# A change to a kernel

A Trainium2 kernel in raw Bass. Each change is traced through the code before it is run; then its result is given, and at the end why.

## The inputs

From the reference program:

~~~python
D_MODEL = 1024
BATCH = 1
SEQ = 512
DEPTH = 2
N_EVEN = (DEPTH + 1) // 2
N_ODD = DEPTH // 2
EPS = 1e-6
D_FF = 2816
N_MEM = 256
XA_HEADS = 4
XA_HEAD_DIM = D_MODEL // XA_HEADS
A_HEADS = 8
A_HEAD_DIM = 64
A_WIDTH = A_HEADS * A_HEAD_DIM
KV_RANK = 256
IDX_HEADS = 8
IDX_DIM = 64
TOPK_MAX = 256
Q_BLOCK = 128
B_WIDTH = D_MODEL - A_WIDTH
B_BLOCKS = 8
B_BLOCK_DIM = B_WIDTH // B_BLOCKS
CONV_W = 4
LRU_C = 8.0
EVEN_SPLITS = (A_WIDTH, KV_RANK, IDX_HEADS * IDX_DIM, IDX_DIM, IDX_HEADS, B_WIDTH, B_WIDTH)
EVEN_IN = sum(EVEN_SPLITS)
GLA_HEADS = 4
GLA_DK = D_MODEL // 2
GLA_DV = D_MODEL
GLA_DKH = GLA_DK // GLA_HEADS
GLA_DVH = GLA_DV // GLA_HEADS
GLA_GATE_RANK = 16
GLA_TAU = 16.0
GLA_CHUNK = 64
ODD_SPLITS = (GLA_DK, GLA_DK, GLA_DV, GLA_GATE_RANK, GLA_DV)
ODD_IN = sum(ODD_SPLITS)
N_FFN1_PRE, N_FFN1_POST, N_MIX_PRE, N_MIX_POST, N_XA_PRE, N_XA_POST, N_MEM_NORM, N_FFN2_PRE, N_FFN2_POST = range(9)
N_NORMS = 9
~~~

The reference program's inputs, by name, type and shape:

~~~text
x: float32 [1, 512, 1024]
mem: float32 [1, 256, 1024]
norms: float32 [2, 9, 1024]
ffn_w_gu: float32 [2, 2, 1024, 5632]
ffn_w_down: float32 [2, 2, 2816, 1024]
xa_w_q: float32 [2, 1024, 1024]
xa_w_kv: float32 [2, 1024, 2048]
xa_w_o: float32 [2, 1024, 1024]
ev_w_in: float32 [1, 1024, 2376]
ev_kv_norm: float32 [1, 256]
ev_w_uk: float32 [1, 256, 512]
ev_w_uv: float32 [1, 256, 512]
ev_conv_w: float32 [1, 4, 512]
ev_conv_b: float32 [1, 512]
ev_w_ra: float32 [1, 8, 64, 64]
ev_b_ra: float32 [1, 8, 64]
ev_w_ri: float32 [1, 8, 64, 64]
ev_b_ri: float32 [1, 8, 64]
ev_lam: float32 [1, 512]
ev_w_out: float32 [1, 1024, 1024]
od_w_in: float32 [1, 1024, 3088]
od_w_g2: float32 [1, 16, 512]
od_b_g: float32 [1, 512]
od_head_norm: float32 [1, 256]
od_w_out: float32 [1, 1024, 1024]
~~~

## The kernel

This version passes the check below. Parts that the changes do not touch are left out, as marked.

~~~python
import math
import numpy as np
import concourse.bass as bass
from concourse import mybir
from contextlib import ExitStack
DM, SEQ, NMEM = 1024, 512, 256
DFF = 2816
P = 128
KT = DM // P
TT = SEQ // P
FT = DFF // P
MT = NMEM // P
EPS = 1e-6
UB = 8
UW = UB * P
# ... lines 16 to 28 left out
PLAIN = 2
SEVEN = FT - PLAIN
# ... lines 31 to 43 left out
UNITS = {
    "ffn": [("gate_up", 2 * FT), ("down", len(DOWN))],
# ... lines 46 to 64 left out
def trunk(nc, parts, x, mem, wstream, cols, gains, post_gains, mem_gains, head_gain, w_ra, w_ri, w_g2, out):
    f32, f32r = mybir.dt.float32, mybir.dt.float32r
    ALU, ACT, AX = mybir.AluOpType, mybir.ActivationFunctionType, mybir.AxisListType
    U, NU = unit_starts(parts)
    NP = len(parts)
    ctx = ExitStack()
    with ctx:
# ... lines 72 to 89 left out
        with ExitStack() as early:
            early.enter_context(nc.sbuf_tensor("x_upper", [P, KT, SEQ], f32r))
            w_late_x = early.enter_context(nc.sbuf_tensor("w_late_x", [P, 2, UW], f32r))
        x_both = sb("x_both", [P, 2, KT, SEQ], f32r)
        x_hi, x_lo = x_both[:, 0, :, :], x_both[:, 1, :, :]
        w_raw = sb("w_raw", [P, 2, UW])
        w_hi = sb("w_hi", [P, SLOTS, UW], f32r)
        w_lo = sb("w_lo", [P, SLOTS, UW], f32r)
# ... lines 98 to 106 left out
        with ExitStack() as own:
# ... lines 108 to 112 left out
            w_raw_odd = part_sb("w_raw_odd", [P, 2, UW])
        with ExitStack() as own:
            w_late = [own.enter_context(nc.sbuf_tensor(f"w_late{n}", [P, 2, UW], f32r)) for n in range(LATE)]
        with ExitStack() as own:
# ... lines 117 to 122 left out
            w_late_c = [part_sb("w_late_c0", [P, 2, UW], f32r)]
# ... lines 124 to 136 left out
            w_late_c += [part_sb(f"w_late_c{n}", [P, 2, UW], f32r) for n in range(1, LATE)]
# ... lines 138 to 192 left out
        w_hi_ready = sem("w_hi_ready")
        w_ready = sem("w_ready")
# ... lines 195 to 284 left out
        for i, (kind, _, _) in enumerate(parts):
            for seg, k in UNITS[kind]:
                for q in range(k):
                    u = U[i, seg] + q
                    KIND.append(kind)
                    if seg == "gate_up" and q >= 2 * PLAIN:
# ... lines 291 to 309 left out
        for i, (kind, _, _) in enumerate(parts):
            for seg, k in UNITS[kind]:
                for q in range(k):
# ... lines 313 to 317 left out
                    if seg == "gate_up" and q >= 2 * PLAIN:
# ... lines 319 to 378 left out
        def split_hi(act, v):
# ... lines 380 to 382 left out
            nc.scalar.activation(weights(v)[0], raw(v), ACT.Copy).then_inc(w_hi_ready, 1)
        def split_lo(dve, v):
            dve.wait_ge(w_hi_ready, v + 1)
            wh, wl = weights(v)
            nc.vector.tensor_tensor(wl, raw(v), wh.bitcast(f32), ALU.subtract).then_inc(w_ready, 1)
# ... lines 388 to 397 left out
        def half_slots(i, first, n):
            s, c = (SLOT[U[i, "gate_up"]] + first // 2) % SLOTS, first % 2 * SEQ
            return w_hi[:, s, c:c + n * SEQ], w_lo[:, s, c:c + n * SEQ]
        def pair_raw(par):
            return (w_raw if par == 0 else w_raw_odd)[:, :, :].rearrange("p a b -> p (a b)")
        def sums(par):
            return f[:, 2 * par:2 * par + 2, :].rearrange("p a b -> p (a b)")
        def pair_count(it, par, per, base):
            return it * (2 * per) + (per * par + base)
# ... lines 407 to 415 left out
        def pair_in(i, it, par, n):
            u = U[i, "gate_up"] + 2 * PLAIN + 2 * par + n
            return it * 16 + (RAW_COUNT[u] - PLAIN // 2) * 16
# ... lines 419 to 425 left out
        SEVENS = [nffn[i] * SEVEN - PLAIN for i in range(NP)]
# ... lines 427 to 430 left out
        def unit_tile(pe, v, like, dst, xh, xl):
            pe.wait_ge(w_ready, v + 1)
# ... lines 433 to 512 left out
        def _(sp):
# ... lines 514 to 521 left out
            for i, (kind, _, _) in enumerate(parts):
                for seg, k in UNITS[kind]:
                    for u in range(max(2, U[i, seg]), U[i, seg] + k):
                        if seg == "down":
                            at = DOWN[u - U[i, seg]]
                            if at == ("block", 1, 0):
                                sp.wait_ge(w_free, U[i, "gate_up"] + 2 * PLAIN + 2)
# ... lines 529 to 531 left out
                            elif at == ("row", 1, BT):
                                sp.wait_ge(w_free, U[i, seg] - 2 + 3)
                                for k in range(BU):
                                    if k == 1:
                                        sp.wait_ge(prod, 5 * (SEVENS[i] + FT))
                                    sp.dma_start(AT22[k], block_rows(i, FT // 2 + BU + k)).then_inc(block_in[1], 16)
                            elif at == ("row", 0, BT):
                                sp.wait_ge(w_ready, U[i, seg] + DOWN.index(("block", 7, BU - 1)) + 1)
# ... lines 540 to 543 left out
                        if RAW[u] >= 2 and u < U[i, seg] + 2 * PLAIN + 4:
                            sp.wait_ge(w_free, U[i, seg] + 3)
                        else:
                            sp.wait_ge(w_ready, RAW_BEFORE[u] + 1)
# ... lines 548 to 557 left out
        def _(pool):
# ... lines 559 to 565 left out
            def even(i):
                count = [0]
                def link(ins):
                    count[0] += 1
                    ins.then_inc(e["pool_link"], 1)
                    pool.wait_ge(e["pool_link"], count[0])
                nc.gpsimd.memset(e_bd[:, :, :, :], 0.0).then_inc(e["bd0"], 1)
                nc.gpsimd.memset(e_xb[:, :, 0:CONV - 1], 0.0).then_inc(e["pad"], 1)
                link(nc.gpsimd.memset(e_tri[:, :], 0.0))
                nc.gpsimd.affine_select(out=e_tri[:, :], in_=e_tri[:, :], compare_op=ALU.is_ge, fill=MASKED, base=0,
                                        pattern=[[-1, P]], channel_multiplier=1).then_inc(e["tri"], 1)
                def fill(b):
                    pool.wait_ge(e["acc"], IH * b)
                    diag = e_sc[:, b - 1, b * P:(b + 1) * P]
                    nc.gpsimd.affine_select(out=diag, in_=diag, compare_op=ALU.is_ge, fill=NOT_CAUSAL, base=0,
                                            pattern=[[-1, P]], channel_multiplier=1).then_inc(e["filled"], 1)
                def conv(c):
                    pool.wait_ge(p_free, PT0[i, "x_b"] + c + 3)
                    w0 = COLS["conv_w"] + c * CONV
                    b0 = COLS["conv_b"] + c
                    for k in range(CONV):
                        if k == 0:
                            link(nc.gpsimd.tensor_scalar(e_xc[:, c, :], e_xb[:, c, 0:SEQ], col[:, w0:w0 + 1],
                                                         col[:, b0:b0 + 1], ALU.mult, ALU.add))
                        else:
                            link(nc.gpsimd.tensor_tensor(tmp[:, 3, :], e_xb[:, c, k:k + SEQ],
                                                         col[:, w0 + k:w0 + k + 1].to_broadcast([P, SEQ]), ALU.mult))
                            ins = nc.gpsimd.tensor_tensor(e_xc[:, c, :], e_xc[:, c, :], tmp[:, 3, :], ALU.add)
                            if k < CONV - 1:
                                link(ins)
                            else:
                                ins.then_inc(e["conv"], 1)
                fill(1)
                conv(0)
                conv(1)
                fill(2)
                conv(2)
                conv(3)
                def lower(v):
                    pool.wait_ge(w_hi_ready, v + 1)
                    pool.wait_ge(w_ready, v)
                    wh, wl = weights(v)
                    nc.gpsimd.tensor_tensor(wl, raw(v), wh.bitcast(f32), ALU.subtract).then_inc(w_ready, 1)
                for v in range(U[i, "x_b"] + 3 + AHEAD, U[i, "q"] + 1 + AHEAD):
                    lower(v)
                    if v == U[i, "x_b"] + 3 + AHEAD:
                        fill(3)
                for c in range(LRUT):
                    T, R, Z = f_r[:, c, :], tmp[:, c, :], e_t[:, c % 2, :]
                    pool.wait_ge(e["sig"], LRUT + c + 1)
                    nc.gpsimd.tensor_tensor(e_xc[:, c, :], e_xc[:, c, :], f_i[:, c, :], ALU.mult).then_inc(e["t2"], 1)
                    pool.wait_ge(e["tanh"], c + 1)
                    link(nc.gpsimd.tensor_scalar(R, R, 0.5, 0.5, ALU.mult, ALU.add))
                    link(nc.gpsimd.tensor_tensor(Z, T, R, ALU.mult))
                    link(nc.gpsimd.tensor_tensor(Z, Z, R, ALU.add))
                    link(nc.gpsimd.tensor_scalar(Z, Z, -1.0, 2.0, ALU.mult, ALU.add))
                    link(nc.gpsimd.tensor_tensor(R, R, Z, ALU.mult))
                    pool.wait_ge(e["t2"], c + 1)
                    nc.gpsimd.tensor_scalar(f_i[:, c, :], R, 2.0, -1.0, ALU.mult, ALU.add).then_inc(e["bv"], 1)
                    if c < 2:
                        lower(U[i, "q"] + 1 + c + AHEAD)
                def poly(c):
                    G, Z = e_gate[:, c, :], e_t[:, c % 2, :]
                    pool.wait_ge(p_free, PT0[i, "gate"] + c + 3)
                    if c >= 2:
                        pool.wait_ge(e["gelu"], c - 1)
                    link(nc.gpsimd.tensor_tensor(Z, G, G, ALU.mult))
                    link(nc.gpsimd.tensor_scalar(Z, Z, 0.044715, 1.0, ALU.mult, ALU.add))
                    nc.gpsimd.tensor_tensor(Z, Z, G, ALU.mult).then_inc(e["poly"], 1)
                poly(0)
                poly(1)
                for c in range(LRUT):
                    pool.wait_ge(e["sqrt"], c + 1)
                    link(nc.gpsimd.tensor_tensor(tmp[:, c, :], e_root[c], tmp[:, c, :], ALU.mult))
                    nc.gpsimd.tensor_tensor(e_xc[:, c, :], tmp[:, c, :], e_xc[:, c, :], ALU.mult)\
                        .then_inc(e["prod"], 1)
# ... lines 642 to 648 stand in the diff
                    pool.wait_ge(u_add, pair_count(it, par, 1, s0 + 1))
                    k5 = tmp[:, 0:1, :]
                    nc.gpsimd.tensor_tensor(act_tile(it, par)[:, 1:2, :], k5[:, :, 0:HB], k5[:, :, HB:SEQ], ALU.add)\
                        .then_inc(u_sum, 1)
# ... lines 653 to 662 stand in the diff
                pool.wait_ge(gs["keep"], 1)
                nc.gpsimd.memset(g_keep[:, :].rearrange("p (c t) -> p c t", t=P)[:, :, 0:1], 0.0)\
                    .then_inc(gs["keep"], 1)
                nc.gpsimd.memset(g_mask[:, :], 1.0).then_inc(gs["mask"], 1)
                pool.wait_ge(gs["mask"], 1)
                nc.gpsimd.affine_select(out=g_mask[:, :], in_=g_mask[:, :], compare_op=ALU.is_ge, fill=0.0, base=0,
                                        pattern=[[1, P]], channel_multiplier=-1).then_inc(gs["mask"], 1)
                nc.gpsimd.memset(g_att[:, :, :], 0.0).then_inc(gs["zero"], 1)
            for i in range(NP):
                if i > 0 and parts[i][0] in ("even", "gla"):
                    pool.wait_ge(h_ready, TT * i)
                if parts[i][0] == "ffn":
                    ffn(i)
                elif parts[i][0] == "even":
                    even(i)
                elif parts[i][0] == "gla":
                    gla(i)
        @block.scalar
        def _(act):
            nc.scalar.dma_start(gain_row, gains[0:1, :]).then_inc(row_in, 16)
            nc.scalar.dma_start(col[:, :], cols).then_inc(cols_in, 16)
            act.sem_inc(p_free, 2)
            def post_square(i, hf, t):
                u0, nu = OUT[i]
                if t < TT - 1:
                    act.wait_ge(o_full, (TT - 1) * (2 * i + hf) + t + 1)
                elif parts[i][0] == "ffn":
                    act.wait_ge(w_free, u0 + (len(DOWN) if hf else DOWN_FIRST) + 2)
                else:
                    act.wait_ge(w_free, u0 + nu * (hf + 1) + 2)
                if TT * 2 * i + TT * hf + t > 0:
                    act.wait_ge(o_sq, TT * (2 * i + hf) + t)
                at = 24 + 4 * hf + t
                nc.scalar.activation(tmp[:, 0, :], out_bank(i, hf, t), ACT.Square,
                                     scale=(2.0 if parts[i][0] == "ffn" else 1.0) / 32,
                                     accum_out=stat[:, i + 1, at:at + 1]).then_inc(o_sq, 1)
            def post(i, t):
                post_square(i - 1, 1, t)
                post_mean(i, t)
            def post_mean(i, t):
                if feeds_selection(i):
                    act.wait_ge(full_ssq, TT * (i - 1) + t + 1)
                    bias = eps[:, 1:2]
                else:
                    act.wait_ge(half_ssq, sum(not feeds_selection(k) for k in range(1, i + 1)))
                    act.wait_ge(o_sq, TT * (2 * i - 1) + t + 1)
                    bias = stat[:, i, t:t + 1]
                nc.scalar.activation(stat[:, i, 4 + t:5 + t], stat[:, i, 28 + t:29 + t], ACT.Sqrt,
                                     bias=bias).then_inc(post_root, 1)
            def next_gain(i):
                nc.scalar.dma_start(gain_bc[:, :], gains[i + 1:i + 2, :].to_broadcast([P, DM])).then_inc(gain_in, 16)
            def norm(i):
                if i == 0:
                    act.preload_act_table(ACT.Sqrt)
                    act.wait_ge(consts, 5)
                def square(t):
                    if i > 0:
                        act.wait_ge(h_ready, TT * (i - 1) + t + 1)
                    else:
                        act.wait_ge(x_in[t], 16)
                    if i + t > 0:
                        act.wait_ge(h_sq, TT * i + t)
                    nc.scalar.activation(tmp[:, 0:2, :].rearrange("p a b -> p (a b)"), h[:, t, :], ACT.Square,
                                         scale=1.0 / 32, accum_out=stat[:, i, 12 + t:13 + t]).then_inc(h_sq, 1)
                    act.wait_ge(h_sq, TT * i + t + 1)
                    nc.scalar.activation(stat[:, i, 16 + t:17 + t], stat[:, i, 12 + t:13 + t], ACT.Sqrt,
                                         bias=eps[:, 0:1]).then_inc(pre_root, 1)
                def upper(t):
                    for b in range(2):
                        act.wait_ge(xT_ready, 2 * TT * i + 2 * t + b + 1)
                        nc.scalar.activation(x_hi[:, 4 * b:4 * b + 4, t * P:(t + 1) * P],
                                             turn_bank(i, t, b).rearrange("p (k c) -> p k c", k=4),
                                             ACT.Copy).then_inc(x_hi_ready, 1)
# ... lines 736 to 806 left out
            def ffn(i):
                n0, u0, s0, d0 = nffn[i] * FT, U[i, "gate_up"], SEVENS[i], U[i, "down"]
# ... lines 809 to 817 left out
                def plain_upper(it, par):
                    act.wait_ge(w_in[2 * par + 1], pair_in(i, it, par, 0))
                    nc.scalar.activation(half_slots(i, 0, 2)[0], pair_raw(par)[:, UW:2 * UW], ACT.Copy)\
                        .then_inc(w_hi_ready, 1)
                def sum_upper(it, par, n, place=None):
                    S = sums(par) if place is None else place
                    act.wait_ge(s_sum, pair_count(it, par, 3, 3 * s0 + 2 + n))
                    nc.scalar.activation(half_slots(i, 2 + 2 * n, 2)[0], S[:, n * UW:(n + 1) * UW], ACT.Copy)\
                        .then_inc(s_hi_ready, 1)
                def last_upper(par):
                    nc.scalar.activation(half_slots(i, 6, 1)[0], pair_raw(par)[:, SEQ:UW], ACT.Copy)\
                        .then_inc(w_hi_ready, 1)
                def keep(it, par, place, src, n):
                    act.wait_ge(prod, pair_count(it, par, 5, 5 * s0 + (1, 2, 3, 4)[n]))
                    if n < 2:
                        act.wait_ge(g_sum, pair_count(it, par, 2, 2 * s0 + 1 + n))
                    else:
                        act.wait_ge(gu_free, n0 + PLAIN + 2)
                        act.wait_ge(u_sum, pair_count(it, par, 1, s0 + 2))
                    nc.scalar.activation(place, bank(SETS[par][src]), ACT.Copy).then_inc(kept, 1)
                def pair_silu(it, par):
                    act.wait_ge(g_fold, pair_count(it, par, 1, s0 + 1))
                    nc.scalar.activation(g_both, g_both, ACT.Silu).then_inc(silu_ready, 1)
                def period(it, par):
                    nxt = (it + par, 1 - par)
                    keep(it, par, K1, 0, 0)
                    act.wait_ge(w_free, pair_count(it, par, 2, u0 + 3))
                    plain_upper(*nxt)
                    keep(it, par, K2, 0, 1)
                    keep(it, par, K5, 1, 2)
                    sum_upper(*nxt, 0)
                    keep(it, par, K3, 0, 3)
                    act.wait_ge(prod, pair_count(it, par, 5, 5 * s0 + 5))
                    sum_upper(*nxt, 1)
                    act.wait_ge(w_free, pair_count(it, par, 2, u0 + 4))
                    last_upper(1 - par)
                    pair_silu(it, par)
                first = (PLAIN // 2, 0)
# ... lines 856 to 869 left out
                with act.Fori(PLAIN // 2, FT // 2 - 1) as it:
                    period(it, 0)
                    period(it, 1)
                period(FT // 2 - 1, 0)
                it, par = FT // 2 - 1, 1
                act.wait_ge(gu_free, n0 + BT + 2)
                act.wait_ge(s_ready, pair_count(it, 0, 2, 2 * s0 + 2))
# ... lines 877 to 879 left out
                split_hi(act, d0)
                keep(it, par, K2, 0, 1)
                keep(it, par, K5, 1, 2)
                split_hi(act, d0 + 1)
                keep(it, par, K3, 0, 3)
                act.wait_ge(prod, 5 * (s0 + FT))
                split_hi(act, d0 + 2)
                pair_silu(it, par)
                act.wait_ge(w_free, d0 + 2)
                act.wait_ge(gu_free, n0 + 2 * BT + 2)
                form_upper(i, 2)
                split_hi(act, d0 + 3)
# ... lines 892 to 898 left out
            def down_upper(i, p):
# ... lines 900 to 909 left out
                nc.scalar.activation(weights(v)[0].rearrange("p (a b) -> p a b", b=HB), T_PLACE[n][k],
                                     ACT.Copy).then_inc(w_hi_ready, 1)
            def down(i):
                d0, n0 = U[i, "down"], nffn[i] * FT
                act.preload_act_table(ACT.Sqrt)
                act.wait_ge(w_free, d0 + 2)
                act.wait_ge(a_sum, 4 * nffn[i] + A_SUMS[5])
                form_upper(i, 5)
                for p in range(len(DOWN)):
# ... lines 919 to 921 left out
                    elif p == 6:
                        act.wait_ge(w_free, d0 + DOWN.index(("block", 2, BU - 1)) + 3)
# ... lines 924 to 951 left out
                    for q in SPLITS.get(p, ()):
                        if q < len(DOWN):
                            down_upper(i, q)
                        elif d0 + q < NU:
                            split_hi(act, d0 + q)
# ... lines 957 to 1315 left out
        def _(dve):
# ... lines 1317 to 1349 left out
            def norm(i):
# ... lines 1351 to 1369 left out
                def lower(t):
                    for b in range(2):
                        dve.wait_ge(x_hi_ready, 2 * TT * i + 2 * t + b + 1)
                        xh = x_hi[:, 4 * b:4 * b + 4, t * P:(t + 1) * P]
                        nc.vector.tensor_tensor(x_lo[:, 4 * b:4 * b + 4, t * P:(t + 1) * P],
                                                turn_bank(i, t, b).rearrange("p (k c) -> p k c", k=4),
                                                xh.bitcast(f32), ALU.subtract).then_inc(x_ready, 1)
# ... lines 1377 to 1401 left out
                    scale(0)
                    keys(1)
                    scale(1)
                    update(i, 3)
                    keys(2)
                    scale(2)
                    keys(3)
                    keys(4)
                    lower(0)
                    scale(3)
                    keys(5)
                    keys(6)
                    lower(1)
                    keys(7)
                    lower(2)
                    keys(8)
                    keys(9)
                    return lower
                else:
                    post(i, 0)
                    update(i, 0)
                    scale(0)
                    post(i, 1)
                    update(i, 1)
                    scale(1)
                    lower(0)
                    lower(1)
                    post(i, 2)
                    update(i, 2)
                    post(i, 3)
                    update(i, 3)
                    scale(2)
                    scale(3)
                    lower(2)
                    lower(3)
            def last_update():
                for t in range(TT - 1):
                    post(NP, t)
                    update(NP, t)
                post(NP, TT - 1)
                update(NP, TT - 1, slice(0, SEQ))
                update(NP, TT - 1, slice(SEQ, 2 * SEQ))
            def ffn(i):
                n0, u0, s0, d0 = nffn[i] * FT, U[i, "gate_up"], SEVENS[i], U[i, "down"]
                def t_form(n, a, op, b):
                    dve.wait_ge(t_sum, 4 * nffn[i] + n) if n else dve.wait_ge(xf_ready, 2 * TT * (nffn[i] + 1))
                    nc.vector.tensor_tensor(xf_block(n), a, b, op).then_inc(t_sum, 1)
                def t_lower(n):
                    dve.wait_ge(t_hi_ready, 4 * nffn[i] + n + 1)
                    nc.vector.tensor_tensor(by_tile(t_lo, n), xf_tiles(n), by_tile(t_hi, n).bitcast(f32), ALU.subtract)\
                        .then_inc(t_ready, 1)
                def mul(j):
                    dve.wait_ge(silu_ready, n0 + j + 1)
                    nc.vector.tensor_tensor(act_raw[:, j, :], bank(2 * (j % 2) + 1), tmp[:, j % 2, :], ALU.mult)\
                        .then_inc(gu_free, 1)
                def first_sums(it, par, place=None):
                    R, S = pair_raw(par), sums(par) if place is None else place
                    for n in range(2):
                        dve.wait_ge(w_in[2 * par + 1 - n], pair_in(i, it, par, n))
                    nc.vector.tensor_tensor(S[:, SEQ:3 * SEQ].rearrange("p (a b) -> p a b", a=2),
                                            R[:, 0:SEQ].rearrange("p (a b) -> p a b", a=1).to_broadcast([P, 2, SEQ]),
                                            R[:, SEQ:3 * SEQ].rearrange("p (a b) -> p a b", a=2), ALU.subtract)\
                        .then_inc(s_sum, 1)
                def second_sum(it, par, place=None):
                    R, S = pair_raw(par), sums(par) if place is None else place
                    dve.wait_ge(s_sum, pair_count(it, par, 3, 3 * s0 + 1))
                    nc.vector.tensor_tensor(S[:, 0:SEQ], R[:, UW:UW + SEQ], S[:, SEQ:2 * SEQ], ALU.subtract)\
                        .then_inc(s_sum, 1)
                def third_sum(it, par, place=None):
                    R, S = pair_raw(par), sums(par) if place is None else place
                    dve.wait_ge(s_sum, pair_count(it, par, 3, 3 * s0 + 2))
                    nc.vector.tensor_tensor(S[:, 3 * SEQ:4 * SEQ], R[:, UW + SEQ:2 * UW], S[:, 0:SEQ], ALU.subtract)\
# ... lines 1474 to 1479 stand in the diff
                def sum_lower(it, par, n, place=None):
                    S = sums(par) if place is None else place
                    dve.wait_ge(s_hi_ready, pair_count(it, par, 2, 2 * s0 + 1 + n))
                    wh, wl = half_slots(i, 2 + 2 * n, 2)
                    nc.vector.tensor_tensor(wl, S[:, n * UW:(n + 1) * UW], wh.bitcast(f32), ALU.subtract)\
                        .then_inc(s_ready, 1)
                def last_lower(it, par):
                    dve.wait_ge(w_hi_ready, pair_count(it, par, 2, u0 + 2))
                    wh, wl = half_slots(i, 6, 1)
                    nc.vector.tensor_tensor(wl, pair_raw(par)[:, SEQ:UW], wh.bitcast(f32), ALU.subtract)\
                        .then_inc(w_ready, 1)
                def gate_first(it, par):
                    dve.wait_ge(kept, pair_count(it, par, 4, 4 * s0 + 1))
                    dve.wait_ge(w_free, pair_count(it, par, 2, u0 + 3))
                    dve.wait_ge(gu_free, pair_count(it, par, 1, n0 + 2))
                    nc.vector.tensor_tensor(g_parts[:, 0, :], bank(SETS[par][2]), K1, ALU.add).then_inc(g_sum, 1)
                def gate_second(it, par):
                    dve.wait_ge(prod, pair_count(it, par, 5, 5 * s0 + 5))
                    nc.vector.tensor_tensor(g_parts[:, 1, :], bank(SETS[par][1]), K2, ALU.add).then_inc(g_sum, 1)
                def up_first(it, par):
                    dve.wait_ge(w_free, pair_count(it, par, 2, u0 + 4))
                    b = SETS[par][0]
                    nc.vector.tensor_reduce(act_tile(it, par)[:, 0, :], bank(b).rearrange("p (a c) -> p c a", a=2),
                                            AX.X, ALU.add).then_inc(u_first, 1)
                def pair_product(it, par):
                    up_first(it, par)
                    pair_mul(it, par)
                def pair_mul(it, par):
                    dve.wait_ge(silu_ready, pair_count(it, par, 1, n0 + 1))
                    dve.wait_ge(u_sum, pair_count(it, par, 1, s0 + 3))
                    dve.wait_ge(u_first, pair_count(it, par, 1, s0 + 1))
                    tile = act_tile(it, par)
                    nc.vector.tensor_tensor(tile, tile, g_both, ALU.mult).then_inc(gu_free, 1)
                def period(it, par, front):
                    nxt = (it + par, 1 - par)
                    front()
                    first_sums(*nxt)
                    second_sum(*nxt)
                    gate_first(it, par)
                    third_sum(*nxt)
                    plain_lower(*nxt)
# ... lines 1521 to 1527 stand in the diff
                    second_sum(*first, first_place)
                    third_sum(*first, first_place)
                if i > 0:
                    weight_sums()
                t_form(0, xf_part(0, 1), ALU.subtract, xf_part(0, 0))
                t_form(1, xf_part(1, 1), ALU.add, xf_part(0, 1))
                t_form(2, xf_part(1, 1), ALU.add, xf_part(0, 0))
                t_form(3, xf_part(1, 0), ALU.subtract, xf_part(1, 1))
                if i == 0:
                    weight_sums()
                plain_lower(*first)
                mul(0)
                t_lower(2)
                t_lower(0)
                sum_lower(*first, 0, first_place)
                t_lower(1)
                sum_lower(*first, 1, first_place)
                t_lower(3)
                last_lower(*first)
                mul(1)
                dve.wait_ge(t_ready, 4 * (nffn[i] + 1))
                it, par = first
                first_sums(it, 1)
                second_sum(it, 1)
                gate_first(it, 0)
                third_sum(it, 1)
                plain_lower(it, 1)
# ... lines 1555 to 1561 stand in the diff
                it = FT // 2 - 1
                pair_product(it, 0)
                dve.wait_ge(s_ready, pair_count(it, 1, 2, 2 * s0 + 2))
                form_lower(i, 1)
                dve.wait_ge(prod, 5 * (s0 + FT) - 4)
                dve.wait_ge(block_in[0], 16 * BU * (nffn[i] + 1))
                first_t(i, 0)
                split_lo(dve, d0)
                dve.wait_ge(gu_free, n0 + FT + 1)
                gate_first(it, 1)
                first_t(i, 1)
                split_lo(dve, d0 + 1)
                gate_second(it, 1)
                first_t(i, 2)
                split_lo(dve, d0 + 2)
                up_first(it, 1)
                pair_mul(it, 1)
                dve.wait_ge(gu_free, n0 + FT + 2)
                nc.vector.tensor_tensor(a_raw(5), a_block(1, 0), a_block(1, 1), ALU.add).then_inc(a_sum, 1)
                form_lower(i, 2)
                split_lo(dve, d0 + 3)
                down(i)
            def form_lower(i, n):
                dve.wait_ge(a_hi, a_count(i, n))
                hi, lo = a_form(n)
                nc.vector.tensor_tensor(lo, a_raw(n), hi.bitcast(f32), ALU.subtract).then_inc(a_ready, 1)
            def first_t(i, k):
                v = U[i, "down"] + k
                dve.wait_ge(w_in[RAW[v]], RAW_COUNT[v] * 16)
                nc.vector.tensor_tensor(T_PLACE[5][k], AT12[k],
                                        raw(v).rearrange("p (a b) -> p a b", b=HB), ALU.subtract).then_inc(w_sum, 1)
            def down_lower(i, p):
                v = U[i, "down"] + p
                what, n, k = DOWN[p]
                if what == "row" or n < 3:
                    split_lo(dve, v)
                    return
                dve.wait_ge(w_hi_ready, v + 1)
                wh, wl = (w.rearrange("p (a b) -> p a b", b=HB) for w in weights(v))
                nc.vector.tensor_tensor(wl, T_PLACE[n][k], wh.bitcast(f32), ALU.subtract).then_inc(w_ready, 1)
            def down(i):
                d0 = U[i, "down"]
                def t_second():
                    dve.wait_ge(block_in[1], 16 * BU * (nffn[i] + 1))
                    dve.wait_ge(w_ready, d0 + DOWN.index(("block", 5, BU - 1)) + 1)
                    for k in range(BU):
                        t = T_PLACE[6][k]
                        nc.vector.tensor_tensor(t, AT22[k], t, ALU.subtract).then_inc(w_sum, 1)
                def t_third():
                    for k in range(BU):
                        t = T_PLACE[7][k]
                        nc.vector.tensor_tensor(t, AT22[k], t, ALU.subtract).then_inc(w_sum, 1)
                def t_fourth():
                    dve.wait_ge(block_in[2], 16 * BU * (nffn[i] + 1))
                    dve.wait_ge(w_ready, d0 + DOWN.index(("block", 6, BU - 1)) + 1)
                    for k in range(BU):
                        t = T_PLACE[4][k]
                        nc.vector.tensor_tensor(t, AT12[k], t, ALU.subtract).then_inc(w_sum, 1)
                def put(b, n):
                    part = ps[:, b:b + 2, :]
                    nc.vector.tensor_tensor(part, part, kept_place(n), ALU.add).then_inc(d_sum, 1)
                for p in range(len(DOWN)):
                    if p == 0:
                        form_lower(i, 5)
                    elif p == 2:
                        dve.wait_ge(a_sum, 4 * nffn[i] + 1)
                        nc.vector.tensor_tensor(a_raw(7), a_block(0, 0), a_block(1, 0), ALU.subtract).then_inc(a_sum, 1)
                    elif p == 3:
                        dve.wait_ge(a_sum, 4 * nffn[i] + 2)
                        nc.vector.tensor_tensor(a_raw(6), a_raw(5), a_block(0, 0), ALU.subtract).then_inc(a_sum, 1)
                    elif p == 4:
                        act_lower(i, BT)
                    elif p == 6:
                        t_second()
                        form_lower(i, 6)
                    elif p == 8:
                        act_lower(i, BT + 1)
                    elif p == 9:
                        t_third()
                    elif p == 10:
                        form_lower(i, 7)
                    elif p == 11:
                        dve.wait_ge(a_sum, 4 * nffn[i] + 3)
                        dve.wait_ge(a_ready, a_count(i, 2))
                        nc.vector.tensor_tensor(a_raw(3), a_block(0, 1), a_raw(6), ALU.subtract).then_inc(a_sum, 1)
                    elif p == 12:
                        dve.wait_ge(d_kept, 4 * nffn[i] + 1)
                        dve.wait_ge(w_free, d0 + DOWN.index(("block", 2, BU - 1)) + 3)
# ... lines 1650 to 1658 left out
                    elif p == 23:
                        dve.wait_ge(d_kept, 4 * nffn[i] + 4)
                        dve.wait_ge(w_free, d0 + DOWN.index(("block", 3, BU - 1)) + 3)
# ... lines 1662 to 1669 left out
                    for q in SPLITS.get(p, ()):
                        if q < len(DOWN):
                            down_lower(i, q)
                        elif d0 + q < NU:
                            split_lo(dve, d0 + q)
            def act_lower(i, q):
                dve.wait_ge(act_hi_ready, nffn[i] * ROWS + q - BT + 1)
                nc.vector.tensor_tensor(act_lo[:, 2 * q:2 * q + 2, :], act_raw[:, 2 * q:2 * q + 2, :],
                                        act_hi[:, 2 * q:2 * q + 2, :].bitcast(f32), ALU.subtract).then_inc(act_ready, 1)
# ... lines 1679 to 1689 left out
            def mem_lower(i):
                c = ncross[i + 1]
                for m in range(MT):
                    for b in range(2):
                        dve.wait_ge(memT_hi, 4 * c + 2 * m + b + 1)
                        nc.vector.tensor_tensor(c_mem_lo[:, 4 * b:4 * b + 4, m * P:(m + 1) * P],
                                                bank(4 + 2 * m + b).rearrange("p (k c) -> p k c", k=4),
                                                c_mem_hi[:, 4 * b:4 * b + 4, m * P:(m + 1) * P].bitcast(f32),
                                                ALU.subtract).then_inc(memT_used, 1)
# ... lines 1699 to 1722 left out
            def cross(i, lower):
                c = ncross[i]
                def key_lo(n):
                    dve.wait_ge(k_hi, 2 * c + n + 1)
                    at = slice(4 * n, 4 * n + 4)
                    nc.vector.tensor_tensor(c_k_lo[:, at, :], c_kT[:, at, :], c_k_hi[:, at, :].bitcast(f32),
                                            ALU.subtract).then_inc(k_lo, 1)
                def value_lo(hf):
                    dve.wait_ge(v_hi, 2 * c + hf + 1)
                    at = slice(hf * SEQ, (hf + 1) * SEQ)
                    nc.vector.tensor_tensor(c_v_lo[:, :, at], ps[:, 2 - 2 * hf:4 - 2 * hf, :],
                                            c_v_hi[:, :, at].bitcast(f32), ALU.subtract).then_inc(v_ready, 1)
# ... lines 1735 to 1746 left out
                def query(j):
                    dve.wait_ge(q_hi, KT * c + j + 1)
                    nc.vector.tensor_tensor(c_q_lo[:, j % 4, :], proj_bank(i, PT0[i, "q"] + j),
                                            c_q_hi[:, j % 4, :].bitcast(f32), ALU.subtract).then_inc(p_free, 1)
                    split_lo(dve, U[i, "q"] + j + AHEAD)
                def outs(g):
                    for o in range(2):
                        dve.wait_ge(at_ohi, O0[i] + 2 * g + o + 1)
                        nc.vector.tensor_tensor(c_olo[:, 2 * g + o, :], bank(4 + o),
                                                c_ohi[:, 2 * g + o, :].bitcast(f32), ALU.subtract).then_inc(at_olo, 1)
                for j in range(3):
                    query(j)
                for m in range(N // 2 + 1):
# ... lines 1760 to 1778 left out
                    if m >= 1:
                        for step in (2 * m - 2, 2 * m - 1):
# ... lines 1781 to 1783 left out
                            nc.vector.tensor_tensor(c_p_lo[:, g % 2, :, at],
                                                    bank(2 + step % 2)[:, 0:MT * P]
                                                    .rearrange("p (k c) -> p k c", k=MT),
                                                    c_p_hi[:, g % 2, :, at].bitcast(f32), ALU.subtract)\
# ... lines 1788 to 1791 left out
            def even(i):
# ... lines 1793 to 1858 left out
                for k in range(2):
                    dve.wait_ge(e["ck_hi"], k + 1)
                    nc.vector.tensor_tensor(e_ck_lo[:, k, :], e_ck[:, k, :], e_ck_hi[:, k, :].bitcast(f32),
                                            ALU.subtract).then_inc(e["ck_ready"], 1)
                take(7)
                a0, o0, N = A0[i], O0[i], AH * TT
                def lower_out(n):
# ... lines 1866 to 1868 left out
                    nc.vector.tensor_tensor(x_lo[:, 2 * j:2 * j + 2, at],
                                            bank(4 + n).rearrange("p (k c) -> p k c", k=2),
                                            x_hi[:, 2 * j:2 * j + 2, at].bitcast(f32), ALU.subtract).then_inc(at_olo, 1)
# ... lines 1872 to 1884 left out
                def lower_y(c):
                    dve.wait_ge(e["y_hi"], c + 1)
                    nc.vector.tensor_tensor(x_lo[:, 4 + c, :], e_xc[:, c, :], x_hi[:, 4 + c, :].bitcast(f32),
                                            ALU.subtract).then_inc(e["y_ready"], 1)
                dve.wait_ge(e["tri"], 1)
                sums = e_st[:, 0:16].rearrange("p (s k) -> p s k", k=4)
                for m in range(N // 2 + 1):
# ... lines 1892 to 1918 left out
                    if m == 0:
                        dve.wait_ge(w_ready, U[i, "q"] + 3 + AHEAD)
# ... lines 1921 to 1941 left out
            def gla(i):
                dve.wait_ge(gs["lr_hi"], 2)
                nc.vector.tensor_tensor(g_lr[32:32 + GR, :], bank(PT0[i, "g_lr"] % 2)[0:GR, :],
                                        g_lr[0:GR, :].bitcast(f32), ALU.subtract).then_inc(p_free, 1)
                dve.wait_ge(gs["w2_hi"], 1)
                nc.vector.tensor_tensor(g_w2[64:64 + GR, :], g_t[64:64 + GR, 0, :], g_w2[64:64 + GR, :].bitcast(f32),
                                        ALU.subtract).then_inc(gs["w2_ready"], 1)
# ... lines 1949 to 1952 left out
                def gate_sums(n):
# ... lines 1954 to 1956 left out
                    link(nc.vector.scalar_tensor_tensor(tmp[:, 1, :], g_kr[:, n, :], 0.0, tmp[:, 0, :],
                                                        ALU.min, ALU.subtract))
# ... lines 1959 to 1962 left out
                    nc.vector.tensor_tensor(tiled, G[:, :, P - 1:P].to_broadcast([P, TT, P]), G, ALU.subtract)\
                        .then_inc(gs["G"], 1)
                    nc.vector.tensor_tensor(tmp[:, 1, :].rearrange("p (c t) -> p c t", t=P), G,
                                            G[:, :, CH - 1:CH].to_broadcast([P, TT, P]), ALU.subtract)\
# ... lines 1967 to 2044 left out
            def gated_lower(T):
                for b in range(2):
                    dve.wait_ge(gs["y_hi"], 2 * T + b + 1)
                    y = tmp[:, 2 * (T % 2) + b, :].rearrange("p (k c) -> p k c", k=4)
                    nc.vector.tensor_tensor(x_lo[:, 4 * b:4 * b + 4, T * P:(T + 1) * P], y,
                                            x_hi[:, 4 * b:4 * b + 4, T * P:(T + 1) * P].bitcast(f32),
                                            ALU.subtract).then_inc(gs["y_ready"], 1)
# ... lines 2052 to 2063 left out
        def _(pe):
# ... lines 2065 to 2082 left out
            def norm(i, banks):
                u0, h0 = U[i, UNITS[parts[i][0]][0][0]], SEQ // 2
                def half_unit(q, hf):
# ... lines 2086 to 2088 left out
                    pe.wait_ge(w_ready, u + 1)
# ... lines 2090 to 2122 left out
            def ffn(i):
                n0, u0 = nffn[i] * FT, U[i, "gate_up"]
                pe.wait_ge(gu_free, n0 + 2)
                norm(i, (0, 1, 2, 3))
                def product(n, dst, start):
                    wh, wl = half_slots(i, n, 1)
# ... lines 2129 to 2136 left out
                def seven(it, par):
                    s0 = SEVENS[i]
                    a, b, c = (bank(n).rearrange("p (a b) -> p a b", a=2) for n in SETS[par])
                    pe.wait_ge(gu_free, pair_count(it, par, 1, n0 + 1))
                    pe.wait_ge(w_ready, pair_count(it, par, 2, u0 + 1))
                    product(0, a, True).then_inc(prod, 1)
                    product(1, c, True).then_inc(w_free, 1)
                    pe.wait_ge(s_ready, pair_count(it, par, 2, 2 * s0 + 1))
                    pe.wait_ge(kept, pair_count(it, par, 4, 4 * s0 + 1))
# ... lines 2146 to 2151 left out
                    pe.wait_ge(s_ready, pair_count(it, par, 2, 2 * s0 + 2))
                    pe.wait_ge(kept, pair_count(it, par, 4, 4 * s0 + 2))
# ... lines 2154 to 2156 left out
                    pe.wait_ge(kept, pair_count(it, par, 4, 4 * s0 + 3))
                    product(5, b, False).then_inc(prod, 1)
                    pe.wait_ge(w_ready, pair_count(it, par, 2, u0 + 2))
                    pe.wait_ge(kept, pair_count(it, par, 4, 4 * s0 + 4))
# ... lines 2161 to 2164 left out
                with pe.Fori(PLAIN // 2, FT // 2) as it:
# ... lines 2166 to 2168 left out
            def down(i):
                d0, n0 = U[i, "down"], nffn[i] * FT
# ... lines 2171 to 2175 left out
                def block_part(n, k, start):
                    v = d0 + DOWN.index(("block", n, k))
                    pe.wait_ge(w_ready, v + 1)
# ... lines 2179 to 2190 left out
                def row_tile(hf, q, t, start, stop):
                    wh, wl = weights(d0 + DOWN.index(("row", hf, q)))
# ... lines 2193 to 2197 left out
                def row(hf, q, tiles, starting=(), ready=None):
                    pe.wait_ge(act_ready, nffn[i] * ROWS + q - BT + 1)
                    pe.wait_ge(w_ready, d0 + DOWN.index(("row", hf, q)) + 1)
# ... lines 2201 to 2224 left out
                pe.wait_ge(w_ready, d0 + len(DOWN))
# ... lines 2226 to 2236 left out
            def output(i, seg, nu, src_hi, src_lo, halves=(0, 1), tile_ready=None):
# ... lines 2238 to 2247 left out
                for hf in halves:
# ... lines 2249 to 2252 left out
                    if by_tile:
                        pe.wait_ge(w_ready, u0 + by_tile)
# ... lines 2255 to 2260 left out
                    for q in range(by_tile, nu - late):
                        if parts[i][0] == "ffn":
                            pe.wait_ge(act_ready, nffn[i] * (FT // 2) + q + 1)
                        pe.wait_ge(w_ready, u0 + hf * nu + q + 1)
# ... lines 2265 to 2271 left out
                    if late:
                        pe.wait_ge(w_ready, u0 + (hf + 1) * nu)
# ... lines 2274 to 2295 left out
            def values(i, seg, group, units, off, xh, xl, tiles, b0):
                for q in range(units):
                    v = U[i, seg] + off + q
                    pe.wait_ge(w_ready, v + 1)
# ... lines 2300 to 2318 left out
            def cross(i):
# ... lines 2320 to 2334 left out
                def query(n):
# ... lines 2336 to 2338 left out
                    if half == 0:
                        pe.wait_ge(p_free, q0 + j + 1)
                        pe.wait_ge(w_ready, u + 1)
# ... lines 2342 to 2371 left out
                def pieces(*which):
                    for q, t in which:
                        pe.wait_ge(w_ready, u0 + q + 1)
# ... lines 2375 to 2425 left out
            def even(i):
# ... lines 2427 to 2430 left out
                def blocks(seg, first, n):
                    for q in range(first, first + n):
                        j, b = divmod(q, UB)
                        u, t = U[i, seg] + j, PT0[i, seg] + j
                        if b == 0:
                            pe.wait_ge(p_free, t + 1)
                            pe.wait_ge(w_ready, u + 1)
# ... lines 2438 to 2491 left out
                pe.wait_ge(w_ready, u + 1)
# ... lines 2493 to 2534 left out
                def out_tile(q, t):
                    pe.wait_ge(w_ready, u0 + q + 1)
# ... lines 2537 to 2656 left out
def square_units(w):
    K, N = w.shape
    kb = -(-K // UW) * UB
    padded = np.zeros((kb * P, N), w.dtype)
    padded[:K] = w
    return padded.reshape(kb // UB, UB, P, N // P, P).transpose(3, 0, 2, 1, 4).reshape(-1, P, UW)
# ... lines 2663 to 2666 left out
def row_units(w):
    K, N = w.shape
    return w.reshape(K // (2 * P), 2, P, N // 512, 512).transpose(3, 0, 2, 1, 4).reshape(-1, P, UW)
def weight_stream(a, parts):
    units = []
    for kind, l, k in parts:
        if kind == "ffn":
            gu = square_units(a["ffn_w_gu"][l, k])
            units.append(gu.reshape(2, FT, P, UW).transpose(1, 0, 2, 3).reshape(-1, P, UW))
# ... lines 2676 to 2680 left out
        elif kind == "even":
# ... lines 2682 to 2686 left out
            uk = a["ev_w_uk"][e].reshape(2, P, 4, P).transpose(1, 2, 0, 3).reshape(1, P, UW)
# ... lines 2688 to 2724 left out
~~~

## The check

Each version is built for the chip and then run in the instruction-level simulator with its race detector on. The run must end, and the outputs must be finite and agree with the reference within bounds. A version can fail by a data race, a semaphore race, a deadlock, NaN or inf, wrong values, a read of memory that it has not written, or a refusal by the build. The simulator fills memory that was never written with NaN and refuses most reads of bytes that still belong to an earlier tile.

## Change 1, to the kernel above

~~~diff
--- before.py
+++ after.py
@@ -642,7 +642,7 @@
                 poly(2)
                 poly(3)
             def ffn(i):
-                s0 = SEVENS[i]
+                s0, u0 = SEVENS[i], U[i, "gate_up"]
                 def up_second(it, par):
                     pool.wait_ge(kept, pair_count(it, par, 4, 4 * s0 + 4))
                     nc.gpsimd.tensor_tensor(K5, K5, K3, ALU.add).then_inc(u_add, 1)
@@ -653,10 +653,22 @@
                 def gate_fold(it, par):
                     pool.wait_ge(g_sum, pair_count(it, par, 2, 2 * s0 + 4))
                     nc.gpsimd.tensor_tensor(g_both, g_both, g_rest, ALU.add).then_inc(g_fold, 1)
-                with pool.Fori(PLAIN // 2, FT // 2) as it:
-                    for par in range(2):
-                        up_second(it, par)
-                        gate_fold(it, par)
+                def last_lower(it, par):
+                    pool.wait_ge(w_hi_ready, pair_count(it, par, 2, u0 + 2))
+                    pool.wait_ge(w_ready, pair_count(it, par, 2, u0 + 1))
+                    wh, wl = half_slots(i, 6, 1)
+                    nc.gpsimd.tensor_tensor(wl, pair_raw(par)[:, SEQ:UW], wh.bitcast(f32), ALU.subtract)\
+                        .then_inc(w_ready, 1)
+                def period(it, par, more=True):
+                    up_second(it, par)
+                    gate_fold(it, par)
+                    if more:
+                        last_lower(it + par, 1 - par)
+                with pool.Fori(PLAIN // 2, FT // 2 - 1) as it:
+                    period(it, 0)
+                    period(it, 1)
+                period(FT // 2 - 1, 0)
+                period(FT // 2 - 1, 1, False)
             def gla(i):
                 nc.gpsimd.memset(g_t[:, 0, :], 0.0).then_inc(gs["w2_zero"], 1)
                 nc.gpsimd.memset(g_keep[:, :], 1.0).then_inc(gs["keep"], 1)
@@ -1474,6 +1486,7 @@
                         .then_inc(s_sum, 1)
                 def plain_lower(it, par):
                     dve.wait_ge(w_hi_ready, pair_count(it, par, 2, u0 + 1))
+                    dve.wait_ge(w_ready, pair_count(it, par, 2, u0))
                     wh, wl = half_slots(i, 0, 2)
                     nc.vector.tensor_tensor(wl, pair_raw(par)[:, UW:2 * UW], wh.bitcast(f32), ALU.subtract)\
                         .then_inc(w_ready, 1)
@@ -1521,7 +1534,6 @@
                     sum_lower(*nxt, 0)
                     gate_second(it, par)
                     sum_lower(*nxt, 1)
-                    last_lower(*nxt)
                 first = (PLAIN // 2, 0)
                 def weight_sums():
                     first_sums(*first, first_place)
@@ -1555,7 +1567,6 @@
                 sum_lower(it, 1, 0)
                 gate_second(it, 0)
                 sum_lower(it, 1, 1)
-                last_lower(it, 1)
                 with dve.Fori(PLAIN // 2, FT // 2 - 1) as it:
                     period(it, 1, lambda: pair_product(it, 0))
                     period(it + 1, 0, lambda: pair_product(it, 1))
~~~

### Trace

1. The diff, hunk by hunk.
   - Pool `ffn`: adds `u0`.
   - Pool `ffn`: new `last_lower`, which waits on `w_hi_ready` and `w_ready`, reads `pair_raw(par)[:, SEQ:UW]` and the hi half slot 6, writes the lo half slot 6 and increments `w_ready`. The loop over `up_second`/`gate_fold` becomes `period`, with the last trip peeled.
   - DVE `plain_lower`: adds a wait on `w_ready` at base `u0`.
   - DVE `period`: drops `last_lower(*nxt)`.
   - DVE prologue: drops `last_lower(it, 1)`; `last_lower(*first)` stays.

2. Do the moved calls cover the same pairs? FT = 22, PLAIN = 2. The old DVE side did (1,0) from `first`, (1,1) after the prologue, then in the loop for it = 1..9 `period(it, 1)` gave (it+1,0) and `period(it+1, 0)` gave (it+1,1), up to (10,1). The Pool now runs it = 1..9: `period(it,0)` gives (it,1) and `period(it,1)` gives (it+1,0), so (1,1) to (10,0). The peeled `period(10,0)` gives (10,1), and `period(10,1,False)` gives none. Together with DVE's (1,0), all 20 pairs are lowered once each.

3. Counts. `pair_count(it,par,2,b)` is 4·it + 2·par + b.
   - Pair (1,0): `plain_lower` waits u0+4 and raises the count to u0+5; DVE's `last_lower` makes it u0+6.
   - Pair (1,1): `plain_lower` waits u0+6, making u0+7; the Pool waits `w_hi_ready` u0+8 and `w_ready` u0+7, making u0+8.
   - Pair (2,0): `plain_lower` waits u0+8, so it follows the Pool's increment.
   - Pair (10,1): `plain_lower` waits u0+42, making u0+43; the Pool makes u0+44, which is d0, since 2·FT = 44.

   Inside the loop every increment waits for the one before it, although two engines now share the semaphore. That part is ordered.

4. Can the new DVE wait deadlock? `plain_lower` for (2,0) needs the Pool's `last_lower` for (1,1). On the Pool that stands behind `up_second(1,0)`, which needs four keeps of pair (1,0), and `gate_fold(1,0)`, which needs `gate_second(1,0)`. DVE issues `gate_second(1,0)` in the prologue, before its loop. ACT's `last_upper(1)` in `period(1,0)` needs only `w_free` after seven (1,0). ACT's `pair_silu` needs `gate_fold`, which precedes the Pool's `last_lower`. No cycle appears.

5. Data of the moved operation. The hi half is complete because the Pool waits for `last_upper` on `w_hi_ready`. The lo half slot 6 is read by PE's last product of the preceding pair; `last_upper` comes after `act.wait_ge(w_free, ... u0 + 4)`, which the Pool inherits. The raw half is loaded, since `last_upper` follows `sum_upper(*nxt, 1)`, which waits for `third_sum`, behind `first_sums` and its two `w_in` waits. The operands are SBUF only, f32 in and f32r out, the form that `lower(v)` in `even` already uses on this engine; the Trainium skill's PSUM page bars GpSimd only from PSUM.

6. Reload of `pair_raw`. The SP waits on `w_ready` counts for the earlier user. The count that ends a pair now comes from the Pool, after `w_hi_ready` from `last_upper`, which follows `third_sum` through `s_sum`. The three DVE sums have therefore read the raw pair by then. The exact `RAW_BEFORE` values are in omitted lines; the counts they name did not change.

7. The exit of the chain: what follows the Pool's increment from d0−1 to d0? The next increment of `w_ready` is `split_lo(dve, d0)`. Its definition is
   `dve.wait_ge(w_hi_ready, v + 1)` followed by the subtraction and `.then_inc(w_ready, 1)`. There is no wait on `w_ready`. Before the change both stood on DVE, where `last_lower` for (10,1) came first in the queue. Is there another path from the Pool's `last_lower(10,1)` to this split?

8. The DVE waits before it, in order:
   - `pair_product(10,0)` needs `w_free` of seven (10,0), `silu_ready`, `u_sum` and DVE's own `u_first`; the Pool's part there is `up_second` and `gate_fold` of (10,0), both ahead of `last_lower(10,1)`.
   - `s_ready` comes from DVE's own `sum_lower`.
   - `form_lower(i, 1)` waits for ACT's `a_hi`.
   - `prod` at `5 * (s0 + FT) - 4` is 96 for the first ffn (s0 = −2), the first product of seven (10,1). PE waits before that product only for `w_ready` at base u0+1, d0−1, the `plain_lower` count.
   - `block_in[0]`, and in `first_t` `w_in` for d0, are loads on the SP.

9. Does `w_hi_ready` at d0+1 bring the order? ACT issues `split_hi(act, d0)` after `last_upper(1)` and `pair_silu(10,0)`, neither behind the Pool's last lower. The lines before it, 877-879, and 380-382 are omitted. They cannot wait for seven (10,1) to end: `keep(..., K2, ...)`, `K5` and `K3` are issued after `split_hi(d0)`, and PE needs those keeps before it finishes. PE's own wait for d0 comes after the keep at base 4·s0+3, hence after `split_hi(d0)`.

10. Could the load of d0 supply it? The printed condition is `sp.wait_ge(w_ready, RAW_BEFORE[u] + 1)` or a `w_free` wait. Only if d0 followed pair (10,1)'s raw half, in `w_raw_odd`, would it name the Pool's increment. The table is omitted. A load behind pair (10,0), the older raw pair, would need at most d0−2. The other printed SP wait, `w_free` at `U[i, "gate_up"] + 2 * PLAIN + 2`, is long met. No printed line makes the load wait for d0.

11. What happens at the value then? With `w_ready` at d0−1, the Pool's `last_lower(10,1)` and DVE's `split_lo(d0)` may each supply d0. PE in seven (10,1) waits `pair_count(10,1,2,u0+2)` = d0 before the product that reads half slot 6. DVE's split could meet that wait while the Pool has not yet written the lo half. The Trainium skill's overview says that engines run in parallel and synchronise only through semaphores. So one wait can be met by different increments, and the read of `w_lo` would be unordered with the Pool's write as a consequence.

12. Weighing. The loop chain is sound, and the new engine's operands are legal. The open place is the hand-over to `down`, where two engines increment `w_ready` with nothing printed between them. In time the Pool would usually be first, so values would probably be right, but a detector of unordered increments should report it. The forecast is a semaphore race on `w_ready` at the end of the first ffn; the doubt is the omitted raw table.

Verdict before the run: it fails with a semaphore race (chance of passing: 13 in 100).

### Result

The version failed with a semaphore race.

~~~text
SemaphoreRace: PE (I-8585) waits for semaphore $105 w_ready >= 44, which can be met by Pool (I-938) (incremented it to 44) and also by DVE (I-4942) (incremented it to 45): on hardware the wait may pass after either.
~~~

## Trying a fix

Steps 7 and 11 found this fault. Pool's `last_lower(10,1)` supplies 44, which is d0 of the first ffn; DVE's `split_lo(dve, d0)` supplies 45 unordered after it. PE's wait for 44 guards half slot 6, so DVE must first wait for that count.

~~~diff
--- before.py
+++ after.py
@@ -1577,4 +1577,5 @@
                 dve.wait_ge(prod, 5 * (s0 + FT) - 4)
                 dve.wait_ge(block_in[0], 16 * BU * (nffn[i] + 1))
+                dve.wait_ge(w_ready, d0)
                 first_t(i, 0)
                 split_lo(dve, d0)
~~~

The wait puts DVE's increment to 45 after the Pool's to 44, and `first_t` behind the Pool's raw read too. Later DVE splits inherit that order. No count changes. The Pool needs only folds and keeps of (10,0) and `last_upper(1)`, all ahead of the wait, so no cycle appears. The remaining risk is a data race over the moved raw read, through left-out placements or reload counts. Chance of passing: 86 in 100.

The patched version passed the check.

The run confirms that the wait closes the race and brings neither a deadlock nor a data race to light; the patched version was not run on a chip. It cures the fault and keeps the whole change. It gives up the overlap of `first_t(i, 0)` with Pool's last lower. The forecast's "needs only" is false: Pool's `last_lower` also waits for `w_ready` at d0−1, which DVE supplies earlier.

## Why change 1 failed

The rule comes from the message: an increment that a wait did not count, but that can also meet it in place of a counted one, must be ordered after that wait or after the increments that it counted, or the waiter may pass before the work that it needs. `split_lo` waits for `w_hi_ready` but not for `w_ready`. Before the change DVE's queue, which the Trainium skill calls strict FIFO, kept the two in order. A chip is exposed too: PE could read the low half before Pool writes it.

The trace in hindsight. The forecast was right, by the right cause; steps 7 to 11 decided it, step 7 by noticing that `split_lo` has no wait on `w_ready`. Step 4 is false in "needs only `w_free`": in ACT's queue `last_upper` also stands behind waits for `prod` and, through `sum_upper`, for `s_sum`. Step 8 is false in "PE waits before that product only for `w_ready`": `seven` also waits there for `gu_free` at n0 + 22, which does not order Pool's last lower. Neither changes the finding. Steps 6, 9 and 10 rested partly on left-out lines; the result settles step 10's doubt about the load of d0, since the detector found no order through it.

To carry over. When one step of a counted chain on a shared semaphore moves to another engine, check the increment just after the chain's last trip as well as those inside the loop: program order may have been its only guard.
